# A change to a kernel

A Trainium2 kernel in raw Bass. Each change is traced through the code before it is run; then its result is given, and at the end why.

## The inputs

From the reference program:

~~~python
D_MODEL = 1024
BATCH = 1
SEQ = 512
DEPTH = 2
N_MIXERS = 2
N_SSD_LAYERS = (DEPTH + 1) // 2
N_DSA_LAYERS = DEPTH // 2
EPS = 1e-6
SSD_EXPAND = 2
SSD_D_INNER = SSD_EXPAND * D_MODEL
SSD_HEAD_DIM = 64
SSD_HEADS = SSD_D_INNER // SSD_HEAD_DIM
SSD_GROUPS = 8
SSD_HEADS_PER_GROUP = SSD_HEADS // SSD_GROUPS
SSD_STATE = 128
SSD_CONV = 4
SSD_CHUNK = 128
SSD_GN = SSD_GROUPS * SSD_STATE
SSD_CONV_DIM = SSD_D_INNER + 2 * SSD_GN
SSD_PROJ = SSD_D_INNER + SSD_CONV_DIM + SSD_HEADS
ATT_HEADS = 16
ATT_KV_HEADS = 4
ATT_Q_PER_KV = ATT_HEADS // ATT_KV_HEADS
ATT_HEAD_DIM = 64
IDX_HEADS = 8
IDX_HEAD_DIM = 64
TOPK_MAX = 256
Q_BLOCK = 128
DSA_Q_END = ATT_HEADS * ATT_HEAD_DIM
DSA_K_END = DSA_Q_END + ATT_KV_HEADS * ATT_HEAD_DIM
DSA_V_END = DSA_K_END + ATT_KV_HEADS * ATT_HEAD_DIM
DSA_QI_END = DSA_V_END + IDX_HEADS * IDX_HEAD_DIM
DSA_KI_END = DSA_QI_END + IDX_HEAD_DIM
DSA_PROJ = DSA_KI_END + IDX_HEADS
MOE_GROUPS = 4
MOE_EXPERTS_PER_GROUP = 4
MOE_TOPK = 2
~~~

The reference program's inputs, by name, type and shape:

~~~text
x: float32 [1, 512, 1024]
c: float32 [1, 1024]
ada_w: float32 [2, 1024, 6144]
ada_b: float32 [2, 6144]
norm_mix: float32 [2, 1024]
norm_ffn: float32 [2, 1024]
ssd_w_in: float32 [1, 1024, 6176]
ssd_conv_w: float32 [1, 4, 4096]
ssd_conv_b: float32 [1, 4096]
ssd_dt_bias: float32 [1, 32]
ssd_a_log: float32 [1, 32]
ssd_d: float32 [1, 32]
ssd_norm: float32 [1, 2048]
ssd_w_out: float32 [1, 2048, 1024]
dsa_w_in: float32 [1, 1024, 2120]
dsa_q_norm: float32 [1, 64]
dsa_k_norm: float32 [1, 64]
dsa_w_out: float32 [1, 1024, 1024]
moe_w_group: float32 [2, 1024, 4]
moe_b_group: float32 [2, 4]
moe_w_expert: float32 [2, 1024, 16]
moe_b_expert: float32 [2, 16]
moe_w1: float32 [2, 16, 1024, 256]
moe_w3: float32 [2, 16, 1024, 256]
moe_w2: float32 [2, 16, 256, 1024]
~~~

## The kernel

This version passes the check below. Parts that the changes do not touch are left out, as marked.

~~~python
from contextlib import ExitStack
import numpy as np
import concourse.bass as bass
from concourse import mybir
F32 = mybir.dt.float32
I32 = mybir.dt.int32
ALU = mybir.AluOpType
ACT = mybir.ActivationFunctionType
AX = mybir.AxisListType
P = 128
D = 1024
SEQ = 512
NT = SEQ // P
KD = D // P
# ... lines 15 to 20 left out
HD = 64
NS = 128
GC = DI // G
# ... lines 24 to 35 left out
NG, EG = 4, 4
NE = NG * EG
FH = 256
HALF = P // 2
NP = NE // 2
OVER = 2 * SEQ // (HALF + 1)
# ... lines 42 to 46 left out
TO_BLOCK = 1.5 * 2 ** 30
assert NT == 4 and P == 128 and BLOCK_AT[RUNS - 1] == NP - 1
ADA_SLOT = KD * D
# ... lines 50 to 56 stand in the diff
    "yg_0": 32, "yg_1": 32, "yg_2": 32, "yg_3": 32,
}
WO_ORDER = (2, 3, 4, 5, 0, 1, 6, 7)
# ... lines 60 to 62 left out
SECOND_LIFE = {
    **{f"exp13_{s}.1": (f"ada_first0{s}", 32) for s in range(4)}, "exp13_4.1": ("ada_first10", 32), "exp13_5.1": ("ada_first11", 32),
    "exp2_0.1": ("group_w0", 16 * G * 2), "exp2_1.1": ("group_w1", 16 * G * 2),
    **{f"wo_piece{n}": (f"ada_first{n // 4}{n % 4}", 16) for n in range(8)},
    "exp2_4.1": ("ada_first12", 32), "exp2_5.1": ("ada_first13", 32), "y_stored_0.1": ("c_in", 64), "y_stored_1.1": ("par_in", 112),
    "pe_t.1": ("pe_x", G * NT), "t_ev0.1": ("d_cv", G * NT), "t_ev1.1": ("a_xe", G * NT), "pe_h.1": ("pe_y", G * NT),
# ... lines 69 to 75 stand in the diff
FIRST_Z = (2, 6, 7, 2)
CREDIT = ("pe_st", "pe_yt", "d_bt", "a_ex", "a_yn", "a_ye", "d_skip", "d_cb", "d_w", "d_y", "d_st", "d_mu",
          "d_ad", "p_y")
def build(nc, t):
    with ExitStack() as ctx:
# ... lines 81 to 83 left out
        def sem(name):
            if name.split(".")[0] not in BY_LAYER:
                name = name.split(".")[0]
            name = SECOND_LIFE.get(name, (name, 0))[0]
            if name not in sems:
                sems[name] = ctx.enter_context(nc.semaphore(name.replace(".", "_l")))
            return sems[name]
        def count(name, value):
            base, _, use = name.partition(".")
            if use and base in BY_LAYER:
                value = value + SECOND_LIFE.get(name, (name, 0))[1]
            elif use:
                value = value + (int(use) - (base == "x_up")) * PER_USE[base] + SECOND_LIFE.get(base, (base, 0))[1]
            return value + (base in CREDIT)
# ... lines 98 to 121 left out
        def tile_bank(i, tt, hh):
            if i == 2:
                return bank[4 + 2 * (tt % 2) + hh]
            return bank[2 * tt + hh] if i == 1 else bank[4 * (tt % 2) + hh]
        def scattered_bank(tt, hh):
            return bank[(4, 6, 0, 2)[tt] + hh]
        def normed_columns(i):
            return late_hT if i == 3 else hT
# ... lines 130 to 134 left out
        bank = [ctx.enter_context(nc.psum_tensor(f"bank{i}", [P, 512], F32)) for i in range(8)]
        sums_dram = nc.dram_tensor("running_sums", (NT, HEADS, P), F32, kind="Internal").ap()
        xn_dram = [nc.dram_tensor(f"xn_rows{l}", (SEQ, D), F32, kind="Internal").ap() for l in range(2)]
        y_dram = nc.dram_tensor("slot_rows", (NB * P, D), F32, kind="Internal").ap()
        x = sb("x_res", [P, NT, D])
        xn = sb("xn", [P, NT, D])
        wts = sb("wts", [P, 4 * EXPERT_SLOT])
        ident = sb("ident", [P, P])
        upto = sb("upto", [P, P])
        notbefore = sb("notbefore", [P, P])
        causal = sb("causal", [P, P])
        ones = sb("ones", [P, P])
# ... lines 147 to 149 left out
        row64 = sb("row64", [P, NE])
        over_base = sb("over_base", [P, NE])
# ... lines 152 to 155 left out
        modcol = sb("modcol", [P, 12, KD])
        adab = sb("adab", [P, 12, KD])
        normw = sb("normw", [P, 4, KD])
        acol = sb("acol", [P, 4, KD])
        ssq = sb("ssq", [P, 4, NT])
        rstd = sb("rstd", [P, 4, NT])
        expo = sb("expo", [P, QK_HEADS])
# ... lines 163 to 168 stand in the diff
                self.at = 0
            def __call__(self, *shape, dt=F32):
                n = int(np.prod(shape))
# ... lines 172 to 181 left out
        xn_flat = xn[:].rearrange("p t d -> p (t d)")
# ... lines 183 to 185 left out
        hT = hT_flat.rearrange("p (k t) -> p k t", k=KD)
# ... lines 187 to 215 left out
        xg = [mv(D) for _ in range(2)]
# ... lines 217 to 224 left out
        late_parts = yo[1][:, 0:2 * GC]
        SETS = NT * (1 + NG)
        logits, cand, oh1, oh2, m4 = (mv(SETS, 4) for _ in range(5))
# ... lines 228 to 302 left out
        def bc(ap, n):
            return ap.unsqueeze(2).broadcast_to([ap.shape[0], ap.shape[1], n])
        def rep(ap, n):
            return ap.unsqueeze(1).broadcast_to([ap.shape[0], n, ap.shape[1]])
# ... lines 307 to 313 left out
        def load_router(eng, l):
            s = sem(f"rt_in.{l}")
            eng.dma_start(rtw[:, :, 0:NG], t["moe_w_group"][l].rearrange("(p k) n -> p k n", k=KD)).then_inc(s, 16)
            eng.dma_start(rtw[:, :, NG:NG + NE], t["moe_w_expert"][l].rearrange("(p k) n -> p k n", k=KD)).then_inc(s, 16)
            eng.dma_start(rtw[:, :, NG + NE:], t["moe_w_expert"][l].rearrange("(p k) n -> p k n", k=KD)[:, :, 0:32 - NG - NE]).then_inc(s, 16)
            eng.dma_start(rtb[:, 0:NG], row_bc(t["moe_b_group"][l], NG)).then_inc(s, 16)
            eng.dma_start(rtb[:, NG:], row_bc(t["moe_b_expert"][l], NE)).then_inc(s, 16)
        block = ctx.enter_context(nc.Block())
        @block.sync
        def _(sp):
# ... lines 324 to 330 left out
            def first_ada(hf):
                for n in range(2):
                    for c in range(2):
                        rows, cols = slice(4 * c, 4 * c + 4), slice(hf * 512, hf * 512 + 512)
                        sp.dma_start(ada[n][:, rows, cols], ada_d[0, n][:, rows, cols]).then_inc(sem(f"ada_first{n}{2 * hf + c}"), 16)
            def first_group(hf, s):
                rows = slice(4 * hf, 4 * hf + 4)
                for dst, col, n in ((0, OFF_X, GC), (GC, OFF_B, NS), (GC + NS, OFF_C, NS)):
                    sp.dma_start(gw[0][:, rows, dst:dst + n], w_in[:, rows, col:col + n]).then_inc(s, 16)
# ... lines 340 to 345 left out
            sp.wait_ge(sem("pe_ada"), 2)
# ... lines 347 to 362 left out
            def store_rows(l, tt):
                sp.wait_ge(sem(f"n_xn.{1 + 2 * l}"), count(f"n_xn.{1 + 2 * l}", tt + 1))
                sp.dma_start(xn_dram[l][tt * P:(tt + 1) * P, :], xn[:, tt]).then_inc(sem(f"xn_stored.{l}"), 16)
# ... lines 366 to 368 left out
            for g in range(G):
# ... lines 370 to 380 left out
                if g == 0:
                    for n in range(0, (OVER + 1) * P, SEQ):
                        rows = min(SEQ, (OVER + 1) * P - n)
                        sp.dma_start(y_dram[(NP - 1) * P + n:(NP - 1) * P + n + rows, :], t["x"][0, 0:rows, :]).then_inc(sem("rows_set"), 16)
# ... lines 385 to 455 left out
            sp.wait_ge(sem("x_up.2"), count("x_up.2", 1))
            sp.dma_start(wq[1], dsa_in[:, :, OFF_Q + 512:OFF_Q + 1024]).then_inc(sem("wq_in"), 16)
            sp.wait_ge(sem("x_up.2"), count("x_up.2", 2))
# ... lines 459 to 462 left out
            sp.wait_ge(sem("x_up.2"), count("x_up.2", 3))
# ... lines 464 to 478 left out
            for i in range(NT):
                sp.wait_ge(sem("x_up.4"), count("x_up.4", i + 1))
# ... lines 481 to 483 left out
        def _(pool):
# ... lines 485 to 506 left out
            def norm(i):
                for tt in range(NT):
                    one = slice(tt, tt + 1)
                    pool.wait_ge(sem(f"n_sq.{i}"), count(f"n_sq.{i}", tt + 1))
                    pool.tensor_tensor(rstd[:, i, one], ssq[:, i, one], expo[:, 0:1], ALU.pow).then_inc(sem(f"n_rs.{i}"), 1)
# ... lines 512 to 523 left out
            pool.wait_ge(sem("d_par"), 1)
            params(0, 0)
            norm_weights(0, 0)
            pool.wait_ge(sem("d_dt"), 1)
            group_sums(0, 0)
            def step(g, j, par, last):
                m = g * NT + j
                if j < NT - 1:
# ... lines 532 to 534 left out
                    pool.tensor_tensor(xd.rearrange("p (h d) -> p h d", d=HD), xdt.rearrange("p (h d) -> p h d", d=HD),
                                       bc(dte[:, j, bass.DynSlice(g * JH, JH)], HD), ALU.mult).then_inc(sem("p_xd"), 1)
# ... lines 537 to 601 left out
        def _(pe):
# ... lines 603 to 605 left out
            def ada_total(rows, at, to=bank[7]):
                for q in range(4):
                    quarter = slice(32 * q, 32 * q + 32)
                    last = pe.matmul(to[quarter, at:at + GC], ones[:, 0:32], rows[:, q * GC:(q + 1) * GC], start=True, stop=True)
                return last
            def ada_product(hf):
# ... lines 612 to 620 left out
                last.then_inc(sem("pe_ada"), 1)
            def turn_x(k):
                for tt in range(NT):
                    last = pe.transpose(bank[k if k < 4 else 2 + k % 2][:, tt * P:(tt + 1) * P], xn[:, tt, k * P:(k + 1) * P], ident[:])
                last.then_inc(sem("n_tr.0"), 1)
            def column_ready(k):
                pe.wait_ge(sem(f"n_ev{k % 2}.0"), k // 2 + 1)
# ... lines 628 to 639 stand in the diff
                pe.wait_ge(sem(f"n_ev1.{i}"), count(f"n_ev1.{i}", tt + 1))
            def hT_ready(i):
                pe.wait_ge(sem(f"n_ev0.{i}"), count(f"n_ev0.{i}", KD // 2))
                pe.wait_ge(sem(f"n_ev1.{i}"), count(f"n_ev1.{i}", KD // 2))
            def gate(i, banks):
                for k in range(KD):
                    last = pe.matmul(bank[banks[k // 4]][:, (k % 4) * P:(k % 4 + 1) * P],
                                     modcol[:, 3 * i + 2, k:k + 1].broadcast_to([P, P]), ident[:], start=True, stop=True)
                    if k % 4 == 3:
                        last.then_inc(sem(f"pe_gate.{i}"), 1)
            def narrow_tokens(parts_bank, w, tokens, cols_in=hT):
# ... lines 651 to 665 left out
            for k in range(KD):
                pe.transpose(bank[6][:, 16 * k:16 * k + 16], small_rows[:, k:D:KD], ident[0:16, 0:16])
                last = pe.transpose(bank[6][:, 384 + 16 * k:400 + 16 * k], small_rows[:, k * P:(k + 1) * P], ident[0:16, 0:16])
            last.then_inc(sem("pe_par"), 1)
# ... lines 670 to 672 left out
            pe.wait_ge(sem("n_xn.0"), NT)
# ... lines 674 to 677 left out
            pe.transpose(bank[6][:, P:2 * P], prow, ident[:])
            pe.transpose(bank[6][:, 2 * P:2 * P + CONV_TILES + CT], brow[0:CONV_TILES + CT, :],
                         ident[0:CONV_TILES + CT, 0:CONV_TILES + CT]).then_inc(sem("pe_par"), 1)
# ... lines 681 to 778 left out
            pe.transpose(bank[4][:, 2 * P:3 * P], acs.rearrange("p c h -> p (c h)"), ident[:]).then_inc(sem("pe_cs"), 1)
            project_z(0, 0, 2)
            project_z(0, 0, 3)
            pe.wait_ge(sem("d_dt"), 1)
# ... lines 783 to 792 left out
            def project_beside(first_one, many):
                for b, n in beside_scan[first_one:first_one + many]:
                    if (b, n) == (2, 0):
                        pe.wait_ge(sem("d_zs"), G * NT)
                    if (b, n) == (0, 0):
                        pe.wait_ge(sem("d_gate.0"), count("d_gate.0", 2))
# ... lines 799 to 858 left out
            tile_out(1, 0)
            pe.wait_ge(sem("d_late"), 2)
            ada_total(late_sum[0], 0, bank[0])
# ... lines 862 to 876 stand in the diff
                hT_ready(i)
                narrow_tokens(router_bank(l), rtw, slice(3 * P, SEQ), normed_columns(i)).then_inc(sem("pe_parts"), 1)
                narrow_sum(2 + 2 * l, bank[4], rt_parts, slice(0, NG + NE)).then_inc(sem(f"pe_rt.{l}"), 1)
                busy(2)
                pe.wait_ge(sem(f"d_m.{l}"), count(f"d_m.{l}", 1))
                ranks = bank[5][:, 0:2 * NT * NE]
                pe.matmul(ranks, ones[:], row_base.rearrange("p c e t -> p (c e t)"), start=True, stop=False)
                pe.matmul(ranks, notbefore[:], rep(MM.rearrange("p e t -> p (e t)"), 2), start=False, stop=False)
                pe.wait_ge(sem(f"d_m.{l}"), count(f"d_m.{l}", 2))
                pe.matmul(ranks, ones[:], rep(incl.rearrange("p e t -> p (e t)"), 2), start=False, stop=True)
                pe.matmul(bank[5][:, 2 * NT * NE:2 * NT * NE + NE], ones[:], incl[:, :, NT - 1], start=True, stop=True
# ... lines 888 to 893 left out
                def turn_rows(b):
                    par = b % 2
                    pe.wait_ge(sem(f"gath{l}_{par}"), 16 * (b // 2) + 16)
                    for hh in range(2):
                        if due(b):
                            pe.wait_ge(sem(f"t_ev{hh}.{l}"), count(f"t_ev{hh}.{l}", b))
                        for k in range(4):
                            kk_ = hh * 4 + k
                            last = pe.transpose(bank[hh][:, k * P:(k + 1) * P], xg[par][:, kk_:D:KD], ident[:])
# ... lines 903 to 916 left out
                def up_part(n, ks):
                    par = n % 2
                    for k in ks:
                        for s, rows in sides(n):
                            last = mm(bank[2 + par][rows, :], xgT[par][:, k, rows], w13[s][:, :, k, :], k, KD)
# ... lines 922 to 924 left out
                def turn_hidden(b):
# ... lines 926 to 928 left out
                    for k in range(2):
                        last = pe.transpose(bank[4][:, k * P:(k + 1) * P], hid[:, k:FH:2], ident[:])
# ... lines 931 to 935 left out
                def down(n):
# ... lines 937 to 939 left out
                    for hh in range(2):
                        for k in range(2):
                            for s, rows in sides(n):
                                last = mm(bank[6 + hh][rows, :], hidT[:, k, rows],
                                          w2s[s][:, k, hh * 512:(hh + 1) * 512], k, 2)
# ... lines 945 to 950 stand in the diff
                for b in range(1, RUNS - 1):
                    up(b)
                    turn_hidden(b - 1)
# ... lines 954 to 957 left out
                for tt in range(NT):
                    last = pe.transpose(bank[5][:, tt * P:(tt + 1) * P], pick[0][:, tt * P:(tt + 1) * P], ident[:])
# ... lines 960 to 996 left out
            def index_pair(tt, pair):
# ... lines 998 to 1003 left out
                for half in range(2):
                    rows = slice(half * HD, (half + 1) * HD)
# ... lines 1006 to 1023 left out
            pe.wait_ge(sem("x_up.2"), count("x_up.2", 3))
# ... lines 1025 to 1085 left out
            def scores(u):
                tt, kv = u // 4, u % 4
                w = (tt + 1) * P
                for i in range(4):
                    h = 4 * kv + i
                    rows = slice((h % 2) * HD, (h % 2 + 1) * HD)
# ... lines 1092 to 1095 left out
            def turn_weights(u):
# ... lines 1097 to 1099 left out
                for c in range(tt + 1):
# ... lines 1101 to 1103 left out
                    for i in range(4):
                        last = pe.transpose(bank[4 + n % 2][:, i * P:(i + 1) * P], Sm[u % 2][:, i, c * P:(c + 1) * P], ident[:])
                    last.then_inc(sem("pe_pt"), 1)
            def spread_rinv(u):
# ... lines 1108 to 1112 left out
                for i in range(4):
                    for s in range(2):
                        h = (2 * a + s) * 4 + i
                        last = pe.matmul(bank[4 + n % 2][s * HD:(s + 1) * HD, i * P:(i + 1) * P],
                                         rinv[:, h:h + 1].broadcast_to([P, HD]), ident[:], start=True, stop=True)
                last.then_inc(sem("pe_pt"), 1)
            def attend(u):
                tt, a = u // 4, u % 4 // 2
                pe.wait_ge(sem("a_pt"), chunks_before(u) + tt + 1)
                if u == 1:
                    pe.wait_ge(sem("d_gate.2"), count("d_gate.2", 2))
# ... lines 1124 to 1144 left out
            for u in range(16):
# ... lines 1146 to 1148 left out
                if u < 14:
                    scores(u + 2)
                if u % 2 == 1:
# ... lines 1152 to 1157 stand in the diff
            for tt in range(NT):
                turn_tile(3, tt)
                if tt == 2:
# ... lines 1161 to 1163 left out
        def _(act):
            credit(act, [n for n in CREDIT if n[0] == "a"])
            def copy(out, in_):
                return act.activation(out, in_, ACT.Copy)
            def square(i, tt):
                if i > 0:
                    act.wait_ge(sem("x_up"), (i - 1) * NT + tt + 1)
                act.activation(xn[:, tt], x[:, tt], ACT.Square, accum_out=ssq[:, i, tt:tt + 1])
                if (i, tt) == (0, 0):
                    act.wait_ge(sem("consts"), 1)
                act.drain()
# ... lines 1175 to 1187 stand in the diff
            act.dma_start(ccol[:], t["c"][0].rearrange("(p k) -> p k", k=KD)).then_inc(sem("c_in"), 16)
            act.dma_start(small_rows[0:12, :], t["ada_b"].rearrange("l (j n) -> (l j) n", j=6)).then_inc(sem("c_in"), 16)
            act.dma_start(small_rows[12:16:2, :], t["norm_mix"]).then_inc(sem("c_in"), 16)
# ... lines 1191 to 1200 left out
            act.activation(cond[:], ccol[:], ACT.Tanh, scale=0.5).then_inc(sem("a_c"), 1)
# ... lines 1202 to 1204 left out
            def column_out(k, src):
                act.activation(hT[:, k, :], src, ACT.Identity, bias=modcol[:, 0, k:k + 1],
                               scale=acol[:, 0, k:k + 1]).then_inc(sem("n_ev1.0"), 1)
# ... lines 1208 to 1212 left out
            copy(hT[:, 5, :], bank[3][:]).then_inc(sem("a_c"), 1)
            act.wait_ge(sem("n_col.0"), 1)
            act.drain()
            column_out(5, hT[:, 5, :])
# ... lines 1217 to 1222 left out
            def conv_in(gn, par, j):
# ... lines 1224 to 1230 left out
                copy(upad[j % 2][:, 3:515], src)
                act.activation(cacc[j % 2], src, ACT.Identity, bias=gp[par][:, j, 4:5],
                               scale=gp[par][:, j, 3:4]).then_inc(sem("a_xe"), 1)
# ... lines 1234 to 1237 left out
            def z_tanh(gn, j):
# ... lines 1239 to 1242 left out
                act.activation(zt, bank[FIRST_Z[j] if opening(gn) else 2][:, 0:GC], ACT.Tanh, scale=0.5).then_inc(sem("a_zt"), 1)
# ... lines 1244 to 1255 left out
            act.drain().then_inc(sem("a_dec"), 1)
# ... lines 1257 to 1272 left out
            def group(g, par, first, last):
                for j in range(NT):
# ... lines 1275 to 1283 left out
                    act.activation(decay, sums[j % 2], ACT.Exp, scale=-1.0).then_inc(sem("a_ex"), 1)
# ... lines 1285 to 1300 left out
                    act.activation(yn, yb, ACT.Square, scale=0.5 * GC ** -0.5, accum_out=yss).then_inc(sem("a_sq"), 1)
# ... lines 1302 to 1309 left out
                    act.activation(yn, yb, ACT.Copy, scale=yrs).then_inc(sem("a_yn"), 1)
            def y_out(g, par, j):
                act.wait_ge(sem("pe_yt"), count("pe_yt", g * NT + j + 1))
                for i in range(2):
                    act.activation(yT[:, bass.DynSlice(g * 2 + i, 1), j * P:(j + 1) * P],
                                   bank[4][:, i * P:(i + 1) * P].unsqueeze(1), ACT.Copy, scale=gn_w[par][:, i:i + 1])
# ... lines 1316 to 1322 left out
            def moe(l):
                i = 1 + 2 * l
                if l == 0:
                    square(1, 0)
                    square(1, 1)
                    tile_out(1, 0)
                    tile_out(1, 1)
# ... lines 1330 to 1337 stand in the diff
                    tile_out(3, 0)
                    square(3, 3)
                    tile_out(3, 1)
                    tile_out(3, 2)
# ... lines 1342 to 1347 stand in the diff
                act.activation(g2, g2, ACT.Exp).then_inc(sem(f"a_r.{l}"), 1)
                def turned(b):
                    par = b % 2
# ... lines 1351 to 1353 left out
                    for k in range(4):
                        act.activation(xgT[par][:, 4 + k, :], bank[1][:, k * P:(k + 1) * P], ACT.Identity,
                                       bias=modcol[:, 3 * i, 4 + k:5 + k], scale=acol[:, i, 4 + k:5 + k])
                    act.drain().then_inc(sem(f"t_ev1.{l}"), 1)
                def gate_tanh(b):
# ... lines 1359 to 1362 left out
                    act.activation(mth, bank[2 + par][:, 0:FH], ACT.Tanh, scale=0.5).then_inc(sem(f"a_mt.{l}"), 1)
                def hidden_turned(b):
# ... lines 1365 to 1367 left out
                    copy(hidT.rearrange("p a b -> p (a b)"), bank[4][:, 0:2 * P]).then_inc(sem(f"a_ht.{l}"), 1)
# ... lines 1369 to 1382 left out
                copy(pickT.rearrange("p t r -> p (t r)"), bank[5][:]).then_inc(sem(f"a_pick.{l}"), 1)
# ... lines 1384 to 1411 left out
            for k in range(4, KD):
                act.activation(hT[:, k, P:2 * P], tile_bank(2, 1, 1)[:, (k - 4) * P:(k - 3) * P], ACT.Identity,
                               bias=modcol[:, 6, k:k + 1], scale=acol[:, 2, k:k + 1])
            act.drain().then_inc(sem("n_ev0.2"), 1)
# ... lines 1416 to 1418 left out
            def rectify(tt, first=0, many=IH):
                w = (tt + 1) * P
                for h in range(first, first + many):
# ... lines 1422 to 1425 left out
                    act.activation(rel[n % 2][:, 0:w], bank[6 + n % 2][:, 0:w], ACT.Relu, scale=HD ** -0.5).then_inc(sem("a_rel"), 1)
            def turned_qk(tt):
                for gi in (0, 1, 2):
# ... lines 1429 to 1431 left out
                    act.activation(dst, bank[6 + n % 2][:].rearrange("p (a b) -> p a b", b=P), ACT.Copy,
                                   scale=qkw[:, gi // 2:gi // 2 + 1]).then_inc(sem("qk_ev"), 1)
            def squares(tt):
# ... lines 1435 to 1441 left out
                if tt < 2:
                    copy(V[:, tt, :], bank[b0 + 2][:, 256:512]).then_inc(sem("a_v"), 1)
# ... lines 1444 to 1446 left out
            for j in range(5):
                act.wait_ge(sem("pe_qi"), j + 1)
                copy(qiT[:, j - 1, :] if j > 0 else kiT, bank[4 + j % 2][:]).then_inc(sem("a_qi"), 1)
# ... lines 1450 to 1468 left out
            def turned_weights(u):
# ... lines 1470 to 1472 left out
                for c in range(u // 4 + 1):
                    act.wait_ge(sem("pe_pt"), base + c + 1)
                    copy(PT[u % 2][:, c, :], bank[4 + (base + c) % 2][:]).then_inc(sem("a_pt"), 1)
            def rinv_out(u):
# ... lines 1477 to 1480 left out
                copy(rbc, bank[4 + n % 2][:]).then_inc(sem("a_pt"), 1)
# ... lines 1482 to 1491 left out
        def _(dve):
            credit(dve, [n for n in CREDIT if n[0] == "d"])
            def tt_(out, a, b, op):
                dve.tensor_tensor(out, a, b, op)
                dve.drain()
# ... lines 1497 to 1502 left out
            def stt(out, a, s, b, op0, op1):
                return dve.scalar_tensor_tensor(out=out, in0=a, scalar=s, in1=b, op0=op0, op1=op1)
# ... lines 1505 to 1507 left out
            def ada_sum(buf, chunks, out=None):
                for k in chunks:
                    if k == 0:
                        ins = dve.tensor_scalar(buf[:, 0], buf[:, 0], cond[:, 0:1], None, ALU.mult)
                    else:
                        ins = stt(out if k == KD - 1 and out is not None else buf[:, 0], buf[:, k], cond[:, k:k + 1],
# ... lines 1514 to 1517 left out
            def ada_out(i, at, pick, col, parts=bank[7]):
                dve.tensor_tensor(pick.rearrange("p (r k) -> p r k", k=KD), parts[:, at:at + GC].rearrange("p (r k) -> p r k", k=KD),
                                  bc(fold[:], KD), ALU.mult)
# ... lines 1521 to 1523 left out
                return dve.tensor_tensor(modcol[:, i, :], col, adab[:, i, :], ALU.add)
            def scale_columns(i):
                dve.drain()
                stt(acol[:, i], modcol[:, 3 * i + 1], 1.0, normw[:, i], ALU.add, ALU.mult).then_inc(sem(f"n_col.{i}"), 1)
                dve.drain()
            def scaled(i, tt):
                dve.wait_ge(sem(f"n_rs.{i}"), count(f"n_rs.{i}", tt + 1))
# ... lines 1531 to 1540 stand in the diff
                    dve.tensor_copy(dst.rearrange("p (q k) -> p k q", k=KD)[:, 4 * hh:4 * hh + 4, :],
                                    bank[banks[hh]][:].rearrange("p (k q) -> p k q", k=4)).then_inc(sem(f"d_gate.{i}"), 1)
            def first_pieces():
                dve.wait_ge(sem("pe_par"), 1)
                rows = bank[6][:, 0:P].rearrange("p (k i) -> p i k", i=16)
                blocked = bank[6][:, 384:512].rearrange("p (k i) -> p i k", i=16)
                dve.tensor_copy(adab[:, 0:2], blocked[:, 0:2, :])
                dve.tensor_copy(adab[:, 2:12], rows[:, 2:12, :])
                dve.tensor_copy(normw[:, 0:1], blocked[:, 12:13, :])
                dve.tensor_copy(normw[:, 1:4], rows[:, 13:16, :])
                dve.drain()
            def first_columns(hf):
                half = slice(4 * hf, 4 * hf + 4)
                dve.wait_ge(sem("pe_ada"), hf + 1)
                dve.tensor_tensor(ada_pick.rearrange("p (a r) -> p a r", r=32),
                                  bank[7][:, hf * GC:(hf + 1) * GC].rearrange("p (a r) -> p a r", r=32), rep(fold[:], KD), ALU.mult)
# ... lines 1557 to 1559 left out
                dve.tensor_tensor(modcol[:, 0:2, half], ada_col.rearrange("p (n k) -> p n k", n=2), adab[:, 0:2, half], ALU.add)
                dve.drain()
                stt(acol[:, 0, half], modcol[:, 1, half], 1.0, normw[:, 0, half], ALU.add, ALU.mult).then_inc(sem("d_ada"), 1)
                dve.drain()
            dve.wait_ge(sem("consts"), 1)
            red(fold[:], ident[:].rearrange("p (g e) -> p e g", e=32), ALU.add)
            dve.wait_ge(sem("a_c"), 1)
            stt(cond[:], cond[:], 1.0, ccol[:], ALU.add, ALU.mult)
# ... lines 1568 to 1573 left out
            def column_out(k, src):
                dve.tensor_scalar(hT[:, k, :], src, acol[:, 0, k:k + 1], modcol[:, 0, k:k + 1],
                                  ALU.mult, ALU.add).then_inc(sem("n_ev0.0"), 1)
# ... lines 1577 to 1581 left out
            dve.tensor_copy(hT[:, 4, :], bank[2][:]).then_inc(sem("d_cond"), 1)
            first_columns(1)
            dve.drain().then_inc(sem("n_col.0"), 1)
            column_out(4, hT[:, 4, :])
            dve.wait_ge(sem("n_tr.0"), 7)
            column_out(6, bank[2][:])
            dve.wait_ge(sem("pe_par"), 2)
            dve.tensor_scalar(cwT.rearrange("p a c -> p (a c)"), bank[6][:, P:P + 160], 0.5, None, ALU.mult)
            dve.tensor_scalar(nwT, bank[6][:, P + 160:P + 160 + CT], 0.5, None, ALU.mult)
            dve.drain().then_inc(sem("d_par"), 1)
# ... lines 1592 to 1599 left out
            def conv_silu(gn, par, j):
                n = gn * NT + j
                dve.wait_ge(sem("a_th"), n + 1)
                stt(xbcT[par][:, j, :], th[j % 2], 1.0, cacc[j % 2], ALU.add, ALU.mult).then_inc(sem("d_mu"), 1)
            def z_silu(gn, par, j):
                n = gn * NT + j
                dve.wait_ge(sem("a_zt"), n + 1)
                stt(zs[par][:, j], zt, 1.0, bank[FIRST_Z[j] if opening(gn) else 2][:, 0:GC], ALU.add, ALU.mult).then_inc(sem("d_zs"), 1)
# ... lines 1608 to 1625 left out
            stt(aa, dt, -1.0, rep(alog, NT), ALU.mult, ALU.mult).then_inc(sem("d_a"), 1)
# ... lines 1627 to 1637 left out
            dve.wait_ge(sem("a_dec"), 1)
            dve.drain().then_inc(sem("d_dt"), 1)
# ... lines 1640 to 1659 left out
            def group(g, par, first, last):
                hs = bass.DynSlice(g * JH, JH)
                for j in range(NT):
                    m = g * NT + j
                    dve.wait_ge(sem("pe_xt"), m + 1)
                    dve.tensor_tensor(heads(xdt), heads(bank[3][:, 0:GC]), bc(dt[:, j, hs], HD), ALU.mult).then_inc(sem("d_xdt"), 1)
                    if due(m):
                        dve.wait_ge(sem("p_y"), count("p_y", m))
                    dve.tensor_tensor(heads(skip), heads(bank[3][:, 0:GC]), bc(dsk[:, hs], HD), ALU.mult).then_inc(sem("d_skip"), 1)
# ... lines 1669 to 1673 left out
                    dve.tensor_tensor(cbm, bank[5][:, 0:P], upto[:], ALU.mult).then_inc(sem("d_cb"), 1)
                    dve.drain()
                    dve.wait_ge(sem("a_ex"), count("a_ex", m + 1))
                    dve.tensor_tensor(wmat, decay, rep(cbm, JH), ALU.mult).then_inc(sem("d_w"), 1)
# ... lines 1678 to 1693 left out
                    elif j < NT - 1:
                        dve.tensor_tensor(heads(state), heads(state), bc(s3[:, j, hs], HD), ALU.mult)
# ... lines 1696 to 1726 left out
            def mixed(tt):
                dve.wait_ge(sem("pe_wo"), CT // 2 - 2 + tt + 1)
                for hh in range(2):
                    half = slice(hh * 512, (hh + 1) * 512)
                    dve.tensor_tensor(xn[:, tt, half], bank[2 * tt + hh][:], gatebc0[:, half], ALU.mult)
                dve.drain()
                dve.tensor_tensor(x[:, tt], x[:, tt], xn[:, tt], ALU.add).then_inc(sem("x_up.1"), 1)
            def routing_constants():
                dve.memset(row_base[:, 0], 0.0)
                dve.tensor_scalar(row_base[:, 1], bc(row64[:], NT), 1.0 / P, None, ALU.mult)
                dve.tensor_scalar(same_expert, rep(pref[:, 0, :], NE), float(NT), None, ALU.is_lt)
                dve.memset(base2[:, 0:1], float(NP * P - HALF))
                dve.drain()
            scale_columns(1)
            mixed(0)
# ... lines 1742 to 1757 stand in the diff
                tt_(cand, cand, rep(pref[:, 0, :], SETS), ALU.mult)
                red(mx3, cand, ALU.max)
                tt_(dst, cand, bc(mx3, 4), ALU.is_equal)
            def expert_sets(v):
                return v.rearrange("p (t s) e -> p t s e", s=1 + NG)[:, :, 1:, :]
            def group_set(v):
                return v.rearrange("p (t s) e -> p t s e", s=1 + NG)[:, :, 0, :]
# ... lines 1765 to 1773 stand in the diff
                onehot(oh2, m4, mx2)
                by_group = [P, NT, NG, EG]
                group = group_set(oh1).unsqueeze(3).broadcast_to(by_group)
                tt_(m4, oh1, oh2, ALU.add)
# ... lines 1778 to 1786 left out
                rank, shifted = (bank[5][:, n * NT * NE:(n + 1) * NT * NE].rearrange("p (e t) -> p t e", t=NT) for n in range(2))
                tot = bank[5][:, 2 * NT * NE:2 * NT * NE + NE]
                ts_(over, tot, -0.5, TO_BLOCK, ALU.add, ALU.add)
                ts_(over, over, -TO_BLOCK, -float(HALF), ALU.add, ALU.add)
                dve.tensor_tensor_scan(base2[:, 1:], ones[:, 0:NE], over, float(NP * P - HALF), ALU.mult, ALU.add)
                dve.drain()
                stt(past, rank, float(HALF), rep(base2[:, 0:NE], NT), ALU.is_ge, ALU.mult)
                dve.drain()
                tt_(past, shifted, past, ALU.add)
                tt_(picked, M, past.unsqueeze(1).broadcast_to([P, 2, NT, NE]), ALU.mult)
# ... lines 1797 to 1799 left out
                tt_(rowf, slf, blk, ALU.subtract)
                tt_(Bm, rep(iota_b[:], 2 * NT), blk.rearrange("p c t -> p (c t)").unsqueeze(2).broadcast_to([P, 2 * NT, NB]),
# ... lines 1802 to 1810 left out
                dve.tensor_tensor(gsh, group_set(logits), bc(mx1.rearrange("p (t s) -> p t s", s=1 + NG)[:, :, 0], 4), ALU.subtract
                                  ).then_inc(sem(f"d_g.{l}"), 1)
                tt_(mx2, mx2, mx1, ALU.subtract)
                tt_(between, mx2.rearrange("p (t s) -> p t s", s=1 + NG)[:, :, 1:], group_set(oh1), ALU.mult)
                dve.tensor_reduce(g2, between, AX.X, ALU.add).then_inc(sem(f"d_e.{l}"), 1)
                tt_(cumi, base2[:, 1:], over_base[:], ALU.subtract)
                ts_(cumi, cumi, float(HALF), 1.0 / P, ALU.add, ALU.mult)
                ts_(keep, cumi[:, NE - 1:NE], SURE + 0.5, None, ALU.is_le)
# ... lines 1819 to 1830 left out
                if l == 0:
                    dve.wait_ge(sem("a_late.0"), count("a_late.0", 1))
# ... lines 1833 to 1912 left out
                def scattered(tt):
# ... lines 1914 to 1917 left out
                    last.then_inc(sem(f"x_up.{2 + 2 * l}"), 1)
# ... lines 1919 to 1948 left out
            def index(tt, h):
# ... lines 1950 to 1955 left out
                else:
                    stt(s, rel[n % 2][:, 0:w], wi[:, tt, h:h + 1], s, ALU.mult, ALU.add).then_inc(sem("d_acc"), 1)
# ... lines 1958 to 2015 left out
            def mask_scores(u):
# ... lines 2017 to 2020 left out
                for i in range(4):
                    dve.wait_ge(sem("pe_s"), 4 * u + i + 1)
                    dve.tensor_tensor_reduce(out=Sm[u % 2][:, i, 0:w], in0=bank[i][:, 0:w], in1=sel[:, tt, 0:w],
                                             scale=HD ** -0.5, scalar=-3e38, op0=ALU.add, op1=ALU.max,
# ... lines 2025 to 2037 left out
            def output(tt, hh):
# ... lines 2039 to 2043 left out
                if hh == 1:
                    ins.then_inc(sem("x_up.3"), 1)
# ... lines 2046 to 2049 left out
            for u in range(16):
# ... lines 2051 to 2056 left out
                if u >= 4 and u % 2 == 1:
                    output(u // 4 - 1, u % 4 // 2)
                if 1 <= u < 10:
                    take(3, 1)
# ... lines 2061 to 2076 stand in the diff
          "moe_w_group", "moe_b_group", "moe_w_expert", "moe_b_expert", "moe_w1", "moe_w3", "moe_w2"]
def kernel(**inputs):
    import concourse.bacc as bacc
# ... lines 2080 to 2086 left out
    tensors["out"] = nc.dram_tensor("out", (1, SEQ, D), F32, kind="ExternalOutput").ap()
# ... lines 2088 to 2090 left out
~~~

## The check

Each version is built for the chip and then run in the instruction-level simulator with its race detector on. The run must end, and the outputs must be finite and agree with the reference within bounds. A version can fail by a data race, a semaphore race, a deadlock, NaN or inf, wrong values, a read of memory that it has not written, or a refusal by the build. The simulator fills memory that was never written with NaN and refuses most reads of bytes that still belong to an earlier tile. The race detector takes semaphore waits and drains, with what follows from them, as order. Queue order serves between TensorE's matmuls and transposes, except in the row-tile case below; on another engine it does not order a compute instruction's write after an earlier compute instruction's read, whatever the distance. It also counts as data races, when nothing orders them, two engines on one PSUM bank and 32-partition quadrant, reads included; two matmuls from different row tiles of one tiling mode into one bank and quadrant; and two Pool instructions in which different Q7 cores both read or both write the same 16 partitions, the cores being counted from each operand's start partition. A wait on an engine's compute instruction covers its earlier compute instructions. Most reads of SBUF or PSUM bytes last written under another tensor's name are refused, padding included.

## Change 1, to the kernel above

~~~diff
--- before.py
+++ after.py
@@ -50,7 +50,7 @@
 EXPERT_SLOT = KD * 2 * FH + 2 * D
 PER_USE = {
     "n_sq": NT, "n_rs": NT, "n_xn": NT, "n_col": 1, "n_tr": KD, "n_ev0": KD // 2, "n_ev1": KD // 2,
-    "a_late": 1, "pe_gate": 2, "d_gate": 2, "x_up": NT,
+    "a_late": 1, "d_rsh": 1, "pe_rsh": 1, "d_rtw": 1, "pe_gate": 2, "d_gate": 2, "x_up": NT,
     "xn_stored": 16 * NT, "rt_in": 80, "pe_rt": 1, "d_g": 1, "d_e": 1, "a_r": 2, "d_m": 2, "pe_rank": 1, "d_r": 2 * NT,
     "pe_idx": 1, "d_idx": 1, "over_ids": 1,
     "d_pick": 1, "pe_pick": 1, "a_pick": 1, "d_last": 1, "pe_sc": 2 * NT,
@@ -69,7 +69,7 @@
     "a_mt.1": ("a_th", G * NT), "d_hid.1": ("d_zs", G * NT), "pe_ht.1": ("pe_xt", G * NT), "a_ht.1": ("a_zt", G * NT),
     "pe_o.1": ("pe_cb", G * NT), "d_yo.1": ("d_xdt", G * NT),
     "d_pick": ("d_v", 1), "pe_pick": ("pe_dt", 1), "a_pick": ("a_dt", 1), "d_last": ("d_a", 1), "pe_sc": ("pe_cs", 2),
-    "a_late": ("a_dec", 1),
+    "a_late": ("a_dec", 1), "d_rsh": ("d_par", 1), "pe_rsh": ("pe_par", 2), "d_rtw": ("d_dt", 1),
     "out_stored": ("first_w", 48), "wq0_in": ("x_in", 16), "wkv0_in": ("sums_stored", 16),
 }
 FIRST_X = (4, 5, 0, 1)
@@ -163,6 +163,7 @@
         epst = sb("epst", [P, 1])
         rtw = sb("rtw", [P, KD, 32])
         rtb = sb("rtb", [P, NG + NE])
+        rsh = upto[:, 0:NG + NE]
         work = sb("work", [P, 18944])
         class Carve:
             def __init__(self):
@@ -628,12 +629,16 @@
             def first_x(k, j):
                 return mm(bank[FIRST_X[j]][:], gw[0][:, k, j * P:(j + 1) * P], hT[:, k, :], k, KD)
             def turn_tile(i, tt):
-                pe.wait_ge(sem(f"n_xn.{i}"), count(f"n_xn.{i}", tt + 1))
+                if i == 2:
+                    pe.wait_ge(sem(f"n_xn.{i}"), count(f"n_xn.{i}", tt + 1))
+                else:
+                    pe.wait_ge(sem(f"x_up.{i}"), count(f"x_up.{i}", tt + 1))
+                rows = xn if i == 2 else x
                 if i > 1 and tt > 1:
                     tile_out(i, tt - 2)
                 for hh in range(2):
                     for k in range(4):
-                        last = pe.transpose(tile_bank(i, tt, hh)[:, k * P:(k + 1) * P], xn[:, tt, 4 * hh + k:D:KD], ident[:])
+                        last = pe.transpose(tile_bank(i, tt, hh)[:, k * P:(k + 1) * P], rows[:, tt, 4 * hh + k:D:KD], ident[:])
                     last.then_inc(sem(f"n_tr.{i}"), 1)
             def tile_out(i, tt):
                 pe.wait_ge(sem(f"n_ev0.{i}"), count(f"n_ev0.{i}", tt + 1))
@@ -862,15 +867,18 @@
             ada_total(late_sum[1], GC, bank[0]).then_inc(sem("pe_ada"), 1)
             tile_out(1, 1)
             gate(1, (2, 3))
+            def shifted_router(l, b):
+                pe.wait_ge(sem(f"d_rsh.{l}"), count(f"d_rsh.{l}", 1))
+                pe.matmul(bank[b][:, 0:NG + NE], ones[:], rsh, start=True, stop=True).then_inc(sem(f"pe_rsh.{l}"), 1)
             def busy(n, b=7):
                 for _ in range(n):
                     pe.matmul(bank[b][:].rearrange("p (a q) -> p a q", q=P), ident[:], rep(ones[:], 4), start=True, stop=True)
             def moe(l):
                 i = 1 + 2 * l
-                pe.wait_ge(sem(f"rt_in.{l}"), count(f"rt_in.{l}", 80))
                 tile_out(i, 2)
                 if l == 0:
-                    pe.wait_ge(sem("a_late.0"), count("a_late.0", 1))
+                    shifted_router(0, 5)
+                pe.wait_ge(sem(f"d_rtw.{l}"), count(f"d_rtw.{l}", 1))
                 narrow_tokens(router_bank(l), rtw, slice(0, 3 * P), normed_columns(i))
                 if l == 0:
                     turn_tile(1, 3)
@@ -945,6 +953,8 @@
                     last.then_inc(sem(f"pe_o.{l}"), 1)
                 busy(6)
                 pe.wait_ge(sem(f"d_idx.{l}"), count(f"d_idx.{l}", 1))
+                if l == 0:
+                    pe.wait_ge(sem("a_late.0"), count("a_late.0", 1))
                 turn_rows(0)
                 up(0)
                 turn_rows(1)
@@ -1152,6 +1162,7 @@
                     attend(u)
                 if u >= 4:
                     project_out(u // 4 - 1, u % 4)
+            shifted_router(1, 5)
             for q in range(4):
                 project_out(NT - 1, q)
             pe.wait_ge(sem("d_xo"), 8)
@@ -1175,13 +1186,17 @@
                 act.activation(ssq[:, i, tt:tt + 1], ssq[:, i, tt:tt + 1], ACT.Identity, bias=epst[:, 0:1], scale=1.0 / D
                                ).then_inc(sem(f"n_sq.{i}"), 1)
             def tile_out(i, tt):
-                if tt == 0:
+                if i == 2 and tt == 0:
                     act.wait_ge(sem(f"n_col.{i}"), count(f"n_col.{i}", 1))
                 act.wait_ge(sem(f"n_tr.{i}"), count(f"n_tr.{i}", 2 * tt + 1))
-                for k in range(4):
-                    act.activation(normed_columns(i)[:, k, tt * P:(tt + 1) * P], tile_bank(i, tt, 0)[:, k * P:(k + 1) * P], ACT.Identity,
-                                   bias=modcol[:, 3 * i, k:k + 1], scale=acol[:, i, k:k + 1])
-                act.drain().then_inc(sem(f"n_ev1.{i}"), 1)
+                if i == 2:
+                    for k in range(4):
+                        act.activation(hT[:, k, tt * P:(tt + 1) * P], tile_bank(i, tt, 0)[:, k * P:(k + 1) * P], ACT.Identity,
+                                       bias=modcol[:, 3 * i, k:k + 1], scale=acol[:, i, k:k + 1])
+                    act.drain().then_inc(sem(f"n_ev1.{i}"), 1)
+                else:
+                    copy(normed_columns(i)[:, 0:4, tt * P:(tt + 1) * P], tile_bank(i, tt, 0)[:].rearrange("p (k t) -> p k t", k=4)
+                         ).then_inc(sem(f"n_ev1.{i}"), 1)
             def parts_out(n, parts, parts_bank):
                 act.wait_ge(sem("pe_parts"), n)
                 copy(parts, parts_bank[:]).then_inc(sem("a_parts"), 1)
@@ -1330,8 +1345,6 @@
                     square(1, 2)
                     tile_out(1, 2)
                     square(1, 3)
-                    act.wait_ge(sem("pe_ada"), 3)
-                    copy(late_parts, bank[0][:]).then_inc(sem("a_late.0"), 1)
                 else:
                     for tt in range(3):
                         square(3, tt)
@@ -1342,6 +1355,10 @@
                 act.wait_ge(sem("rows_set"), 16 * (-(-(OVER + 1) * P // SEQ)))
                 tile_out(i, 3)
                 parts_out(2 + 2 * l, rt_parts, router_bank(l))
+                if l == 0:
+                    act.wait_ge(sem("pe_ada"), 3)
+                    copy(late_parts, bank[0][:]).then_inc(sem("a_late.0"), 1)
+                act.wait_ge(sem(f"n_col.{i}"), count(f"n_col.{i}", 1))
                 act.wait_ge(sem(f"d_g.{l}"), count(f"d_g.{l}", 1))
                 act.activation(gsh, gsh, ACT.Exp).then_inc(sem(f"a_r.{l}"), 1)
                 act.wait_ge(sem(f"d_e.{l}"), count(f"d_e.{l}", 1))
@@ -1531,10 +1548,27 @@
                 dve.tensor_scalar(xn[:, tt], x[:, tt], rstd[:, i, tt:tt + 1], None, ALU.mult).then_inc(sem(f"n_xn.{i}"), 1)
             def tile_out(i, tt):
                 dve.wait_ge(sem(f"n_tr.{i}"), count(f"n_tr.{i}", 2 * tt + 2))
-                for k in range(4):
-                    dve.tensor_scalar(normed_columns(i)[:, 4 + k, tt * P:(tt + 1) * P], tile_bank(i, tt, 1)[:, k * P:(k + 1) * P],
-                                      acol[:, i, 4 + k:5 + k], modcol[:, 3 * i, 4 + k:5 + k], ALU.mult, ALU.add)
-                dve.drain().then_inc(sem(f"n_ev0.{i}"), 1)
+                if i == 2:
+                    for k in range(4):
+                        dve.tensor_scalar(hT[:, 4 + k, tt * P:(tt + 1) * P], tile_bank(i, tt, 1)[:, k * P:(k + 1) * P],
+                                          acol[:, i, 4 + k:5 + k], modcol[:, 3 * i, 4 + k:5 + k], ALU.mult, ALU.add)
+                    dve.drain().then_inc(sem(f"n_ev0.{i}"), 1)
+                else:
+                    dve.tensor_copy(normed_columns(i)[:, 4:8, tt * P:(tt + 1) * P],
+                                    tile_bank(i, tt, 1)[:].rearrange("p (k t) -> p k t", k=4)).then_inc(sem(f"n_ev0.{i}"), 1)
+            def router_columns(l):
+                i = 1 + 2 * l
+                dve.wait_ge(sem(f"rt_in.{l}"), count(f"rt_in.{l}", 80))
+                dve.tensor_scalar(rsh, rtw[:, 0, 0:NG + NE], modcol[:, 3 * i, 0:1], None, ALU.mult)
+                for k in range(1, KD):
+                    dve.drain()
+                    last = stt(rsh, rtw[:, k, 0:NG + NE], modcol[:, 3 * i, k:k + 1], rsh, ALU.mult, ALU.add)
+                last.then_inc(sem(f"d_rsh.{l}"), 1)
+                dve.drain()
+                dve.tensor_tensor(rtw[:], rtw[:], bc(acol[:, i], 32), ALU.mult).then_inc(sem(f"d_rtw.{l}"), 1)
+            def router_bias(l):
+                dve.wait_ge(sem(f"pe_rsh.{l}"), count(f"pe_rsh.{l}", 1))
+                dve.tensor_tensor(rtb[:], rtb[:], bank[5][:, 0:NG + NE], ALU.add)
             def gate(i, banks, dst):
                 for hh in range(2):
                     dve.wait_ge(sem(f"pe_gate.{i}"), count(f"pe_gate.{i}", hh + 1))
@@ -1742,16 +1776,18 @@
             scaled(1, 0)
             mixed(1)
             scaled(1, 1)
+            router_columns(0)
             mixed(2)
             tile_out(1, 0)
             tile_out(1, 1)
             scaled(1, 2)
             mixed(3)
             tile_out(1, 2)
+            tile_out(1, 3)
             scaled(1, 3)
             dve.wait_ge(sem("pe_ada"), 3)
+            router_bias(0)
             routing_constants()
-            tile_out(1, 3)
             def onehot(dst, vals, mx):
                 red(mx, vals, ALU.max)
                 tt_(cand, vals, bc(mx, 4), ALU.is_equal)
@@ -1765,9 +1801,9 @@
             def moe(l):
                 i = 1 + 2 * l
                 dve.wait_ge(sem(f"pe_rt.{l}"), count(f"pe_rt.{l}", 1))
-                dve.wait_ge(sem(f"rt_in.{l}"), count(f"rt_in.{l}", 80))
-                tt_(logits.rearrange("p (t s) e -> p t (s e)", s=1 + NG), bank[4][:, 0:80].rearrange("p (t e) -> p t e", e=20),
-                    rep(rtb[:], NT), ALU.add)
+                by_token = logits.rearrange("p (t s) e -> p t (s e)", s=1 + NG)
+                tt_(by_token, bank[4][:, 0:80].rearrange("p (t e) -> p t e", e=20), bc(rstd[:, i], NG + NE), ALU.mult)
+                tt_(by_token, by_token, rep(rtb[:], NT), ALU.add)
                 onehot(oh1, logits, mx1)
                 stt(m4, oh1, NEG, logits, ALU.mult, ALU.add)
                 dve.drain()
@@ -2061,16 +2097,16 @@
                 if u == 9:
                     taken(3)
             scale_columns(3)
+            router_columns(1)
             for tt in range(3):
                 scaled(3, tt)
+            router_bias(1)
             for hh in range(2):
                 output(NT - 1, hh)
-            tile_out(3, 0)
-            tile_out(3, 1)
+            for tt in range(NT):
+                tile_out(3, tt)
             scaled(3, 3)
             routing_constants()
-            tile_out(3, 2)
-            tile_out(3, 3)
             moe(1)
 INPUTS = ["x", "c", "ada_w", "ada_b", "norm_mix", "norm_ffn", "ssd_w_in", "ssd_conv_w", "ssd_conv_b", "ssd_dt_bias",
           "ssd_a_log", "ssd_d", "ssd_norm", "ssd_w_out", "dsa_w_in", "dsa_q_norm", "dsa_k_norm", "dsa_w_out",
~~~

### Trace

1. The hunks in order.
 - PER_USE gains `d_rsh`, `pe_rsh`, `d_rtw`, one each. SECOND_LIFE puts them on `d_par` after 1, `pe_par` after 2, `d_dt` after 1.
 - `rsh = upto[:, 0:NG + NE]`: 20 columns of `upto`.
 - PE `turn_tile`: for i = 1 and 3 it waits on `x_up` and transposes `x`.
 - PE `shifted_router`: `ones` times `rsh` into bank 5. `moe` drops its `rt_in` wait, waits on `d_rtw`, and moves the `a_late.0` wait to before `turn_rows(0)`.
 - PE calls `shifted_router(1, 5)` before the last `project_out` calls.
 - ACT and DVE `tile_out` become plain copies for i = 1 and 3. ACT's late copy of bank 0 and its `n_col` wait move down.
 - DVE gains `router_columns` and `router_bias`, the logits are multiplied by `rstd`, and `tile_out` calls move.

2. Do the new semaphore names count right? `sem("d_rsh.0")` strips to `d_rsh`, then `d_par`. `count("d_rsh.0", 1)` = 1 + 0 + 1 = 2, and layer 1 gives 3. The printed first life is one DVE increment, `dve.drain().then_inc(sem("d_par"), 1)`. `pe_rsh` gives 3 and 4 on `pe_par`, which the PE increments twice. `d_rtw` gives 2 and 3 on `d_dt`, incremented once by the DVE. Each semaphore keeps a single incrementing engine, with the increments on its compute instructions or drains, so here different increments cannot meet one wait.

3. Is the algebra right? The old value was sum over d of (rstd·x·acol + shift)·W, plus b. The new one is rstd·(x·(acol·W)) + shift·W + b. `rtw` is loaded as `(p k) n`, so row 8p + k sits at [p, k]; the transpose takes `4 * hh + k:D:KD`, the same d. `rsh` sums over k and `ones[:]` sums over partitions, giving every token partition the same 20 values. `bc(rstd[:, i], NG + NE)` is [128, 4, 20], matching bank 4's (t e). The product has one PSUM input, which is legal. `modcol[:, 3 * i]` was already used by ACT after only `n_col.1`, incremented in `scale_columns(1)`, so it exists before `router_columns(0)`.

4. Same-engine hazards in `router_columns`: `dve.drain()` stands before every `stt` of k = 1..7, and another stands before `rtw` is scaled in place. `scale_columns` ends with a drain, so `acol` is ready. `router_bias` writes `rtb` without a drain, but `routing_constants` contains `dve.drain()` before `moe`. The bank operand is [128, 20] against `rtb` [128, 20]. The third router DMA fills columns 20:32, so no unwritten byte is scaled.

5. Who else reads `upto`? The printed reader is `cbm`, in the SSD group on DVE, with drains before `router_columns(0)`. The MoE rank product uses `notbefore`. Other uses, in the early sums or the DSA layer, are left out; a later one would see damaged columns. No printed line shows such a reader.

6. PE reading `x`, i = 1: `mixed(tt)` reads banks 2tt and 2tt+1, drains, then adds into `x` with `x_up.1`. For tt = 0, 1, 3 the waits are 1, 2, 4, so both the `x` rows and the bank reads are covered. For i = 3 the counts are 8 + tt + 1 = 9..12, incremented in `output` at hh = 1. The later scatter into `x` is on DVE after its `tile_out` waits on `n_tr`, so PE's reads are finished. The DMA of `xn` still waits on `n_xn`.

7. Bank 5 in layer 0: it last held tile 2's second half. `tile_out(i, 2)` on PE waits for both readers before `shifted_router(0, 5)`. DVE reads it in `router_bias(0)`. The next printed PE write is `ranks`, after `d_m.0`. DVE's `router_bias` precedes its routing work, and DVE makes M in `moe`; the `d_m` increment itself is left out.

8. Bank 5 in layer 1: could ACT still read it from `rinv_out(15)`? There are 40 weight chunks and 8 spreads; if the spread comes last, its n = 47 lands in bank 5, while `attend(15)` waits only for 43 + 4 = 47. That looks open. However, `shifted_router(1, 5)` waits on `d_rsh.1`, which follows the whole DVE u loop. The product of attention output and `rbc` is tensor by tensor with a PSUM operand, so it cannot be Pool's, nor ACT's with its per-partition scale; DVE must wait for `rbc` inside that loop. The suspicion closes through that chain, although its line is left out. On the other side, `turn_tile(3, 1)` writes bank 5. Its own `x_up` count of 10 is old, but `pe.wait_ge(sem("d_xo"), 8)` stands before it, and `output(3, ·)` follows `router_bias(1)` on DVE.

9. The late total in bank 0: ACT now copies it after `parts_out(2, ...)`, and PE writes `router_bank(0)` without waiting for the copy. If `router_bank(0)` were bank 0, the total would be destroyed. Its definition is left out. Banks 6 and 7 are filled by `turn_tile(1, 3)` before ACT reads the parts, and 2 and 3 hold the gate, so it need not be 0: bank 1 is free after `tile_out(1, 0)`. The next printed write of bank 0 is `turn_rows(0)`, and the moved wait precedes it. DVE still waits on `a_late.0` before using the parts.

10. Deadlock, layer 0. DVE's `tile_out(1, 3)` waits for `n_tr.1` = 8. PE reaches `turn_tile(1, 3)` after `n_ev0` = 3 and `n_ev1` = 3, `d_rsh`, `d_rtw` and `x_up` = 4, all produced by DVE before that call or by ACT's `tile_out(1, 2)`. ACT's `square(1, 3)` needs only `x_up`. ACT waits for `pe_ada` 3 after the parts, which PE issued earlier. No cycle appears.

11. Deadlock, layer 1. `router_columns(1)` needs `rt_in.1` = 80; the issuing place is left out. PE's `shifted_router(1)` needs only `d_rsh.1`. `router_bias(1)` then proceeds, `output(3, ·)` follows, and `x_up` reaches 12 before DVE's `tile_out(3, 0)`. ACT has `square(3, 3)` after `tile_out(3, 0)`, with `x_up` satisfied. `turn_tile(3, 2)` waits for one evacuation by each engine, both reachable. `scaled(3, 3)` comes last and nothing before it waits on it.

12. Removed waits on ACT: `n_col.i` now stands before the `d_g` wait, ahead of `turned`, which reads `acol`. The evacuation copies read no column. A single copy carries its own completion increment, replacing four instructions and a drain. `rstd` tile 3 is waited for in `scaled(i, 3)` before `moe`.

13. Weighing: no fault is established on the printed lines. The riskiest new access is PE's early use of `router_bank(0)` before ACT takes bank 0, resting on an unseen bank number; the moved `a_late.0` wait before `turn_rows(0)` closes the printed overwrite. Next comes the reuse of `upto`. Should either fail, wrong values would be the likely form. The forecast is a pass.

Verdict before the run: it passes the check (chance of passing: 77 in 100).

### Result

The version passed the check. It also gave the right result on a Trainium2 chip.

## Why change 1 passed

A near version failed with a data race:

~~~text
RaceCondition: Single-core race (core 0)
WRITE(rtw) without proper synchronization with prior op READ(rtw) which is DVE instruction #586, but this WRITE is only synchronized with DVE instructions through #585.
Prior Instruction I-9398 : DVE TensorScalarPtr out=[dt.float32@upto_set:[[128, 128], [1, 20]]] in=[dt.float32@rtw_set+224:[[256, 128], [1, 20]], dt.float32@modcol_set+31:[[96, 128], [1, 1]], dt.float32@upto_set:[[128, 128], [1, 20]]] op0=AluOpType.mult reverse0=False op1=AluOpType.add reverse1=False apply_transpose=False is_tensor_scalar_addr=False is_scalar_tensor_tensor=True is_tensor_tensor_scan=False negate_second_output=False  update:S[d_par]++1
[cut]
~~~

From that version to this one:

~~~diff
--- before.py
+++ after.py
@@ -876,7 +876,7 @@
             def moe(l):
                 i = 1 + 2 * l
+                tile_out(i, 2)
                 if l == 0:
                     shifted_router(0, 5)
-                tile_out(i, 2)
                 pe.wait_ge(sem(f"d_rtw.{l}"), count(f"d_rtw.{l}", 1))
                 narrow_tokens(router_bank(l), rtw, slice(0, 3 * P), normed_columns(i))
@@ -1565,4 +1565,5 @@
                     last = stt(rsh, rtw[:, k, 0:NG + NE], modcol[:, 3 * i, k:k + 1], rsh, ALU.mult, ALU.add)
                 last.then_inc(sem(f"d_rsh.{l}"), 1)
+                dve.drain()
                 dve.tensor_tensor(rtw[:], rtw[:], bc(acol[:, i], 32), ALU.mult).then_inc(sem(f"d_rtw.{l}"), 1)
             def router_bias(l):
~~~

The place that could most easily have broken is the in-place rescale of `rtw` in `router_columns`. The last `stt`, k = 7, still reads `rtw[:, 7, 0:20]` when `dve.tensor_tensor(rtw[:], rtw[:], bc(acol[:, i], 32), ALU.mult)` overwrites the whole tensor on the same engine.

The deciding rule comes from the check and the message: Vector queue order does not order a write after an earlier read. The drains inside the loop stand before each `stt`, so the last of them covers only the instructions ahead of the k = 7 one.

The near version lacked `dve.drain()` after `last.then_inc(sem(f"d_rsh.{l}"), 1)`. Its message names the pair. The prior read is at `rtw_set+224` (7 · 32) with `modcol_set+31` (3 · 8 + 7), so it is i = 1, k = 7, and it carries `update:S[d_par]++1`, the `d_rsh.0` increment. That is instruction #586, while the write was synchronized only through #585. The added drain covers #586.

The passing version also ran correctly on the chip. Whether the near version would go wrong there was not run; the Trainium skill's VectorE page measures stale same-engine read-after-write, not this write-after-read.

The trace in hindsight. The forecast was right. Step 4 covers the pair in the message: it names the drain before each `stt` of k = 1..7 and "another stands before `rtw` is scaled in place", the very line the near version lacked. The final ranking put bank 0 and `upto` first, though the run shows the `rtw` rescale one drain away from a race. Steps 5, 7, 8, 9 and 11 leaned on left-out lines: later readers of `upto`, the `d_m` increment, the `rbc` reader, `router_bank` and the issue of `rt_in.1`. The pass settles those doubts for the simulator, and the correct chip result agrees.

To carry over. When a tensor is rescaled in place on VectorE right after a chain that reads it, check for a drain or wait between the last read and the write, because drains placed before each step of the chain leave its last instruction uncovered.
